# A change to a kernel

A Trainium2 kernel in Tile. Each change is traced through the code before it is run; then its result is given, and at the end why.

## The inputs

From the reference program:

~~~python
D_MODEL = 1024
BATCH = 1
SEQ = 1024
DEPTH = 2
GRID_W = 64
CTX_LEN = 256
FOURIER_W = D_MODEL // 4
FOURIER_GC = 64
FOURIER_GROUPS = FOURIER_W // FOURIER_GC
DIFF_HD = 64
DIFF_VD = 2 * DIFF_HD
DIFF_HEADS = (D_MODEL - FOURIER_W) // DIFF_VD
QK_W = DIFF_HEADS * 2 * DIFF_HD
V_W = DIFF_HEADS * DIFF_VD
EVEN_IN_W = FOURIER_W + 2 * QK_W + V_W
DIFF_SCALE = DIFF_HD ** -0.5
Q_BLOCK = 128
ROPE_BASE = 10000.0
ROPE_FREQS = DIFF_HD // 4
S5_W = D_MODEL // 2
S5_GC = 16
S5_GROUPS = S5_W // S5_GC
S5_STATE = 64
GMLP_W = D_MODEL // 2
GMLP_GC = 128
GMLP_GROUPS = GMLP_W // GMLP_GC
CHUNK = 128
ODD_IN_W = S5_W + 2 * GMLP_W
MIX_W = D_MODEL
FFN_W = 4 * D_MODEL
LN_EPS = 1e-5
ALPHA = (2 * DEPTH) ** 0.25
BETA = (8 * DEPTH) ** -0.25
N_EVEN = (DEPTH + 1) // 2
N_ODD = DEPTH // 2
kernel_name = 'hybrid_fourier_diffattn_s5_gmlp_diffusion_trunk'
_first_inputs = setup_inputs
_narrow_inputs = setup_inputs
~~~

The reference program's inputs, by name, type and shape:

~~~text
x: float32 [1, 1024, 1024]
c: float32 [1, 1024]
ctx: float32 [1, 256, 1024]
c_ctx: float32 [1024]
w_mod: float32 [2, 1024, 6144]
b_mod: float32 [2, 6144]
w_out: float32 [2, 1024, 1024]
b_out: float32 [2, 1024]
ln_mix_g: float32 [2, 1024]
ln_mix_b: float32 [2, 1024]
w_ffn1: float32 [2, 1024, 4096]
b_ffn1: float32 [2, 4096]
w_ffn2: float32 [2, 4096, 1024]
b_ffn2: float32 [2, 1024]
ln_ffn_g: float32 [2, 1024]
ln_ffn_b: float32 [2, 1024]
w_in_ab: float32 [1, 1024, 2560]
lam_q1: float32 [1, 64]
lam_k1: float32 [1, 64]
lam_q2: float32 [1, 64]
lam_k2: float32 [1, 64]
subln_g: float32 [1, 128]
w_in_cd: float32 [1, 1024, 1536]
s5_lam_re: float32 [1, 2, 32, 64]
s5_lam_im: float32 [1, 2, 32, 64]
s5_log_dt: float32 [1, 2, 32]
s5_b_re: float32 [1, 2, 32, 64, 16]
s5_b_im: float32 [1, 2, 32, 64, 16]
s5_c_re: float32 [1, 2, 32, 16, 64]
s5_c_im: float32 [1, 2, 32, 16, 64]
s5_d: float32 [1, 512]
w_glu: float32 [1, 512, 512]
b_glu: float32 [1, 512]
w_sp: float32 [1, 4, 128, 128]
b_sp: float32 [1, 4, 128]
~~~

## The kernel

This version passes the check below. Parts that the changes do not touch are left out, as marked.

~~~python
import math
from contextlib import ExitStack
from itertools import islice
import numpy as np
import concourse.bass as bass
import concourse.tile as tile
from concourse import mybir
import concourse._compat as _compat
def _warn_once_fixed(msg, *args, **kwargs):
    kwargs.pop("level", None)
_compat.warn_once_per_call_stack = _warn_once_fixed
_compat.log.warn_once_per_call_stack = _warn_once_fixed
# ... lines 13 to 20 left out
OP = mybir.AluOpType
# ... lines 22 to 25 left out
L = 1024
LC = 256
NT = 10
# ... lines 29 to 35 left out
def consts():
# ... lines 37 to 42 left out
    cf = np.stack([c, c], axis=2).reshape(L, 64)
    sf = np.stack([-s, s], axis=2).reshape(L, 64)
    rope = np.stack([cf, sf], axis=1).reshape(128, 8, 2, 64)
# ... lines 46 to 62 left out
class Prog:
    def __init__(self, tc, A, ctx, stop=None):
        self.tc, self.nc, self.A, self.ctx, self.stop = tc, tc.nc, A, ctx, stop
        self.nq = 0
    def pool(self, name, bufs=1, side=None, space=None, ctx=None):
        kw = dict(name=name, bufs=bufs)
        if side:
            kw["side"] = side
        if space is not None:
            kw["space"] = space
        if space is not DR:
            kw["reuse_waits"] = "tile"
        return (ctx or self.ctx).enter_context(self.tc.tile_pool(**kw))
    def dma(self, out, in_):
# ... lines 77 to 87 stand in the diff
            nc.scalar.activation(out, in_, AF.Copy)
        elif eng == "v":
            nc.vector.tensor_copy(out, in_)
        else:
            nc.gpsimd.tensor_scalar(out, in_, 1.0, 0.0, op0=OP.mult, op1=OP.add)
    def lo(self, eng, out, in_, hi):
        e = self.nc.vector if eng == "v" else self.nc.gpsimd
        e.tensor_tensor(out, in_, hi.bitcast(F32), op=OP.subtract)
    def split(self, hi, lo, in_, eh="a", el="v"):
        self.hi(eh, hi, in_)
        self.lo(el, lo, in_, hi)
    def rsqrt_(self, out, var, tmp):
        nc = self.nc
        nc.scalar.activation(tmp, var, AF.Sqrt, bias=self.eps)
# ... lines 102 to 111 left out
    def setup(self):
        nc, A = self.nc, self.A
        self.cst = self.pool("cst")
        self.dram = self.pool("dram", space=DR)
        c = self.cst
# ... lines 117 to 146 left out
    def mod_pe(self, l, c0, wp, pp):
        nc, A = self.nc, self.A
        ps = [pp.tile([128, 512], F32, name="mps", bufs=4) for _ in range(4)]
        for kt in range(8):
            w = wp.tile([128, 2048], F32, name="wm", bufs=3)
# ... lines 152 to 154 left out
            for b in range(4):
                nc.tensor.matmul(ps[b][:2], self.sil[:, kt], w[:, b * 512:(b + 1) * 512], start=kt == 0, stop=kt == 7)
        row = wp.tile([2, 2048], F32, name="mrow", bufs=1)
        for b in range(4):
            nc.scalar.activation(row[:, b * 512:(b + 1) * 512], ps[b][:2], AF.Copy)
# ... lines 160 to 165 left out
    def xn(self, pool, x, bufs=3):
        mv = self.ln_stats(pool, x)
        xn = pool.tile([128, 1024], F32, name="xn", bufs=bufs)
        self.nc.vector.tensor_scalar(xn, x, mv[:, 0:1], mv[:, 3:4], op0=OP.subtract, op1=OP.mult)
        return xn
    def p0(self):
        nc, A, tc = self.nc, self.A, self.tc
        self.hTc = ExitStack()
        hp = self.pool("hT", side="left", ctx=self.hTc)
        self.hTh = hp.tile([128, 8, TOK], F32R, name="hTh")
        self.hTl = hp.tile([128, 8, TOK], F32R, name="hTl")
        self.foc = ExitStack()
        fp = self.pool("fo", side="right", ctx=self.foc)
        with ExitStack() as c:
            p = self.pool("p0", side="right", ctx=c)
            pp = self.pool("p0p", space=PS, ctx=c)
            raw = {}
            wm = {}
            order = (0, 1, 2, 3, 4, 5, 6, 7, 8, 9)
            def load_x(j):
# ... lines 186 to 188 left out
                raw[j] = x
# ... lines 190 to 196 left out
            lp = p.tile([64, 2], F32, name="lp")
            le = p.tile([128, 2], F32, name="le")
            ps = [pp.tile([128, 512], F32, name="mps", bufs=4) for _ in range(4)]
            def mod_k(kt):
                for b in range(4):
                    nc.tensor.matmul(ps[b][:2], self.sil[:, kt], wm[kt, b // 2][:, b % 2 * 512:b % 2 * 512 + 512], start=kt == 0, stop=kt == 7)
# ... lines 203 to 257 left out
        nc, A = self.nc, self.A
# ... lines 259 to 272 left out
    def fourier(self):
        nc, A = self.nc, self.A
        with ExitStack() as c:
# ... lines 276 to 280 left out
            def channels(j):
                ps = pp.tile([128, 512], F32, name="zps", bufs=3)
# ... lines 283 to 294 left out
            def rows(a, P):
# ... lines 296 to 301 left out
                def mirror():
                    lo = 1 if a == 0 else 0
# ... lines 304 to 358 left out
            for a in range(2):
                ps = pp.tile([128, 256], F32, name="P", bufs=4)
# ... lines 361 to 370 left out
        w = self.WR[h, q] = self.aw.tile([128, 2, 384], F32, name="wr", bufs=2)
# ... lines 372 to 374 left out
    def split_w(self, h, q):
        wh = self.aw.tile([128, 2, 384], F32R, name="wh", bufs=4)
        wl = self.aw.tile([128, 2, 384], F32R, name="wl", bufs=4)
        self.W[h, q] = wh, wl
        self.split(wh, wl, self.WR[h, q], "a", WLO)
    def attention(self):
        nc, A = self.nc, self.A
        with ExitStack() as c:
# ... lines 383 to 386 left out
            sub = p.tile([128, 128], F32, name="sub")
# ... lines 388 to 396 left out
            def build_c(h):
                kh = p.tile([128, 2, LC], F32R, name="kch", bufs=2)
                kl = p.tile([128, 2, LC], F32R, name="kcl", bufs=2)
                K = KR[h].rearrange("p j c a d -> p j c (a d)")
# ... lines 401 to 406 left out
            def build_k(h, cc):
# ... lines 408 to 410 left out
                K = KR[h].rearrange("p j c a d -> p j c (a d)")
# ... lines 412 to 440 left out
            def score(s, cc):
# ... lines 442 to 445 left out
                if cc == 0:
                    s.B = pp.tile([128, 2, LC], F32, name="B", bufs=1)
# ... lines 448 to 496 left out
                s.on = p.tile([128, 128], F32, name="on", bufs=1)
# ... lines 498 to 519 left out
            def z_out(h, j, z):
# ... lines 521 to 529 left out
                cf = rope[:, j, None, 0].to_broadcast([128, 4, 64])
# ... lines 531 to 543 left out
            N = len(seq)
# ... lines 545 to 551 left out
            def part(n, h, i, o):
# ... lines 553 to 605 left out
        p, A = self.py, self.A
# ... lines 607 to 612 left out
        nc, A = self.nc, self.A
# ... lines 614 to 617 left out
            self.wo.append([p.tile([128, 4, 1024], F32R, name=f"wo{z}") for z in "hl"])
# ... lines 619 to 631 left out
    def mod_rows(self, l, p, pp, tag, bufs, j0=0, j1=48):
# ... lines 633 to 643 left out
    def small(self, p):
        return p.tile([128, 8], F32, name="sc", bufs=6)
    def rstd(self, o):
        self.nc.scalar.activation(o, o, AF.Sqrt, bias=self.eps, scale=1.0 / 1024)
        self.nc.vector.reciprocal(o, o)
    def add_res(self, t, src, res, sc, G=None, eng="v"):
# ... lines 650 to 655 left out
    def post(self, t, g, b, scr, sc, tmp=None):
        nc = self.nc
        V = nc.vector
        V.tensor_scalar(sc[:, 1:2], sc[:, 0:1], -1.0 / 1024, None, op0=OP.mult)
        nc.scalar.activation(scr, t, AF.Square, bias=sc[:, 1:2], accum_out=sc[:, 2:3])
# ... lines 661 to 669 left out
    def norm_stats(self, t, scr, sc):
        nc = self.nc
        V = nc.vector
        V.tensor_scalar(sc[:, 5:6], sc[:, 4:5], -1.0 / 1024, None, op0=OP.mult)
        nc.scalar.activation(scr, t, AF.Square, bias=sc[:, 5:6], accum_out=sc[:, 6:7])
# ... lines 675 to 682 left out
    def gate_rows(self, p, l, j0, s, bias, G=None, GB=None, by=1 / ALPHA):
        G = G if G is not None else p.tile([128, 1024], F32, name="G", bufs=1)
# ... lines 685 to 687 left out
        self.nc.gpsimd.tensor_tensor(GB, G, GB, op=OP.mult)
# ... lines 689 to 691 left out
    def h_group(self, p, pp, xns, oh, ol, vi, sc, sh, tag="tps", ef="v", el="v", th="hf"):
        nc = self.nc
        n = len(xns) * 128
        for kt in range(8):
# ... lines 696 to 709 left out
    def p2(self):
        nc, A = self.nc, self.A
        self.h2c, self.h2cc, self.pxc = ExitStack(), ExitStack(), ExitStack()
        hp = self.pool("h2x", side="right", ctx=self.h2c)
        self.h2 = {0: (hp.tile([128, 8, L], F32R, name="h2h"), hp.tile([128, 8, L], F32R, name="h2l"))}
        m = self.modT[0]
        cx, cp, co, ct = self.pxc, ExitStack(), ExitStack(), ExitStack()
        px = self.pool("p2x", side="right", ctx=cx)
        po = self.pool("p2o", side="right", space=PS, ctx=co)
        pp = self.pool("p2p", side="left", space=PS, ctx=cp)
# ... lines 720 to 745 left out
        def hg(a, pp=pp, tag="tps"):
# ... lines 747 to 755 left out
        def prod(j):
# ... lines 757 to 763 left out
            for kt in range(8):
                h, l = yt[j, kt // 4]
                wh, wl = self.wo[kt // 4]
                for n in range(2):
                    ns = slice(n * 512, (n + 1) * 512)
# ... lines 769 to 793 left out
        self.ffw = self.ff_weights(0)
        self.ffw[1](0, 0)
        self.accc = ExitStack()
        self.acc = self.pool("acc", side="left", ctx=self.accc).tile([128, NT, 1024], F32, name="acc")
# ... lines 798 to 804 left out
    def ff_psum(self, i):
        self.ffp = (self.ffp if i else ()) + (self.pool(f"ffp{i}", side="left", space=PS, ctx=self.ffc),)
    def ff_weights(self, l, G2=None):
        nc, A = self.nc, self.A
        w1v = A["w_ffn1"][l].rearrange("(k p) n -> p k n", p=128)
        cf, self.ffc = ExitStack(), ExitStack()
        p = self.pool("ffw", side="left", ctx=cf)
        W1, W2 = {}, {}
        def pair(k, q=None):
            return [(q or p).tile([128, 512], F32R, name=f"{k}{z}", bufs=4 if q else 3) for z in "hl"]
        def load(i, f, el="v", raw=None, to=None):
            for q in range(2):
                w = raw[q] if raw else p.tile([128, 4, 128], F32, name="w1r", tag="wr", bufs=4)
                if not raw:
                    self.dma(w, w1v[:, q * 4:q * 4 + 4, f * 128:(f + 1) * 128])
                W1[i, q] = pair("w1", to)
                self.split(*W1[i, q], w.rearrange("p k n -> p (k n)"), "a", el)
            for q in range(2):
                w = p.tile([128, 512], F32, name="w2r", tag="wr", bufs=4)
                d = self.dma(w, A["w_ffn2"][l, f * 128:(f + 1) * 128, q * 512:q * 512 + 512])
                if i == 0:
                    self.last = d
                if G2 is not None:
                    nc.gpsimd.tensor_tensor(w, w, G2[:, q * 512:q * 512 + 512], op=OP.mult)
                W2[i, q] = pair("w2", to)
                self.split(*W2[i, q], w, "a", el)
        return cf, load, W1, W2, p, pair
    def ffn(self, l, jobs, hook, preset=False, late=99, last=()):
        nc, A = self.nc, self.A
        acc = self.acc
        b1 = self.cst.tile([128, 32], F32, name=f"b1{l}")
        self.dma(b1, A["b1T"][l])
        ch = [(*self.h2[0], 0, 512, 0), (*self.h2[0], 512, 1024, 4)]
        ch.append((0, 0, 0, 256, 8))
        _, load, W1, W2, _, _ = self.ffw
        p = self.pool("ff", side="left", ctx=self.ffc)
        if l:
            self.ff_psum(0)
        self.ff_psum(1)
        pp, pq = self.ffp
        AH = {}
        N = len(jobs)
        fresh = set() if preset else set(range(NT))
        def ff1(i, c):
            f = (jobs[i][0] if i < N else last[i - N])
            hh, hl, s0, s1, t0 = ch[c] if c < 2 else (*self.h2[1], *ch[c][2:])
            n = s1 - s0
            ps = pp.tile([128, 512], F32, name="f1", bufs=2)
            for kt in range(8):
                wh, wl = (w[:, kt % 4 * 128:kt % 4 * 128 + 128] for w in W1[i, kt // 4])
                self.mm3(ps[:, :n], wh, wl, hh[:, kt, s0:s1], hl[:, kt, s0:s1], kt == 0, kt == 7)
                if n == 512:
                    hook(i, p, pp, kt)
            a = p.tile([128, 512], F32, name="a", bufs=2)
            nc.scalar.activation(a[:, :n], ps[:, :n], AF.Relu, bias=b1[:, f:f + 1])
            nc.gpsimd.tensor_tensor(a[:, :n], a[:, :n], a[:, :n], op=OP.mult)
            k = "" if n == 512 else "c"
            AH[i, c] = [p.tile([128, n], F32R, name=z + k, bufs=4 if n == 512 else 2) for z in ("ah", "al")]
            self.split(*AH[i, c], a[:, :n])
        def ff2(i, j, ks=None, ps=None):
            c = j // 4
            end = i == N
            ts = slice(j * 128 - ch[c][4] * 128, j * 128 - ch[c][4] * 128 + 128)
            ps = ps or [None, None]
            ks = ks or (range(N, N + len(last)) if end else (i,))
            for n in range(2):
                if ps[n] is None:
                    ps[n] = pq.tile([128, 512], F32, name="f2", bufs=5)
                for k in ks:
                    ah, al = AH[k, c]
                    self.mm3(ps[n], ah[:, ts], al[:, ts], *W2[k, n], not end or k == N, not end or k == N + len(last) - 1)
            if end and ks[-1] < N + len(last) - 1:
                return ps
            for n in range(2):
                ns = slice(n * 512, (n + 1) * 512)
                if j in fresh:
                    nc.scalar.activation(acc[:, j, ns], ps[n], AF.Copy)
                elif end:
                    if n == 0:
                        self.sc[j] = self.small(self.cst)
                    nc.vector.scalar_tensor_tensor(acc[:, j, ns], acc[:, j, ns], 1.0, ps[n], op0=OP.mult, op1=OP.add,
                                                   accum_out=self.sc[j][:, 5 * n:5 * n + 1])
                else:
                    nc.vector.tensor_tensor(acc[:, j, ns], acc[:, j, ns], ps[n], op=OP.add)
            fresh.discard(j)
        tiles = lambda i: [j for c in jobs[i][1] for j in range(ch[c][4], ch[c][4] + (ch[c][3] - ch[c][2]) // 128)]
        for i in range(N):
            if i + 1 < N:
                load(i + 1, jobs[i + 1][0], "v" if i + 1 < late else "p")
            todo = tiles(i - 1) if i else []
            cs = jobs[i][1]
            for k, c in enumerate(cs):
                ff1(i, c)
                hook(i, p, pp)
                for j in todo[len(todo) * k // len(cs):len(todo) * (k + 1) // len(cs)]:
                    ff2(i - 1, j)
                    hook(i, p, pp)
            if i == N - 1 and last:
                load(N, last[0])
        if last:
            hook(N, p, pp)
            todo = tiles(N - 1)
            for k in range(len(last)):
                if k + 1 < len(last):
                    load(N + k + 1, last[k + 1], to=self.lastp)
                ff1(N + k, 0)
                for j in todo[len(todo) * k // len(last):len(todo) * (k + 1) // len(last)]:
                    ff2(N - 1, j)
            ff1(N, 1)
            for j in range(4):
                ff2(N, j)
                hook(N + 1 + j, p, pp)
            for k in range(1, len(last)):
                ff1(N + k, 1)
            part = {j: ff2(N, j, range(N, N + len(last) - 1)) for j in LT}
            for j in range(4, 8):
                ff2(N, j, *((range(N + len(last) - 1, N + len(last)), part[j]) if j in part else ()))
                hook(N + 1 + j, p, pp)
            return p, pp, pq
        for j in tiles(N - 1):
# ... lines 925 to 930 stand in the diff
        def fin(b, ac):
            for _ in range(wait):
                yield
            z = pp.tile([128, 4, 2], F32, name=zt[0], bufs=zt[1])
            for j in range(4):
                for s_ in range(streams):
                    nc.tensor.matmul(z[:, j, s_:s_ + 1], ac[s_][:, j * 128:(j + 1) * 128], self.ones[:, 0:1], start=True, stop=True)
            js = slice(4 * b, 4 * b + 4)
            o = self.modT[l][:, js, 0:streams]
            nc.vector.tensor_tensor(o, z[:, :, 0:streams], self.bmod[:, l, js, None].to_broadcast([128, 4, streams]), op=OP.add)
            if b in (2, 3, 8, 9):
                nc.vector.tensor_scalar(o, o, 1.0, None, op0=OP.add)
        for b in blocks:
            ac = [p.tile([128, 512], F32, name="mac", tag=mt[0], bufs=mt[1]) for s_ in range(streams)]
            for kt in range(8):
                w = p.tile([128, 512], F32, name="wm", tag=wt[0], bufs=wt[1])
                self.dma(w, A["w_mod"][l, kt * 128:(kt + 1) * 128, b * 512:(b + 1) * 512])
                for s_ in range(streams):
# ... lines 949 to 953 left out
                    elif kt == 0:
# ... lines 955 to 957 left out
                next(last, None)
                yield
            last = fin(b, ac)
            if not wait:
                next(last, None)
                yield
        for _ in last:
            yield
    def ffn0(self):
        nc, A = self.nc, self.A
        m, m1, acc = self.modT[0], self.modT[1], self.acc
        K = KT0
        jobs = [(0, (0, 1)), (1, (0, 1, 2)), (0, (2,))] + [(f, (0, 1, 2)) for f in range(2, 32 - K)] + [(f, (2, 0)) for f in range(32 - K, 32)] + [(f, (1,)) for f in range(32 - K, 32)]
        iB = 33
        at = []
        x = 9
        for n, d, gap in PACE:
            x += gap
            for _ in range(n):
                at.append(int(x))
                x += d
        parts = {x: at.count(x) for x in at}
        st = dict(n=0, fl=None, fs=None, tail=None, hc=None)
        c0 = ExitStack()
        T = self
        def hcols(a):
            if a < 8:
                return self.cols(self.h2[0], a * 128)
            o = [lambda kt, t=t: t[:, kt].rearrange("k (t c) -> k c t", t=8) for t in self.h2[1]]
            return (*o, lambda z: z.rearrange("k (c t) -> k c t", t=8))
        def hg(a, tag, ef, el, pp):
            s = int(a >= 8)
            return self.h_group(st["p0"], pp, [acc[:, a], acc[:, a + 1]], *hcols(a), m1[:, 8:16, s], m1[:, 0:8, s], tag, ef, el)
        def rows(s):
            p = st["p0"]
            st["G"] = p.tile([128, 1024], F32, name="G", bufs=1)
            self.mod_row(st["G"], 0, 40, s)
        def post(j, eng):
# ... lines 996 to 998 left out
            t = acc[:, j]
            sc = self.small(self.cst)
# ... lines 1001 to 1006 left out
        def tail_a(pp):
            p = st["p0"] = self.pool("t0", side="right", ctx=c0)
# ... lines 1009 to 1013 left out
        def hook(i, p, pp, mid=None):
            if mid is not None:
# ... lines 1016 to 1021 left out
            if i == 1 and not st["hc"]:
                self.pxc.close()
                hp = self.pool("h2c", side="right", ctx=self.h2cc)
                self.h2[1] = (hp.tile([128, 8, LC], F32R, name="h2ch"), hp.tile([128, 8, LC], F32R, name="h2cl"))
                st["hc"] = self.h_group(p, pp, [acc[:, 8], acc[:, 9]], *self.cols(self.h2[1], 0), m[:, 32:40, 1], m[:, 24:32, 1], "ms", th="a")
# ... lines 1027 to 1030 left out
            if i == 0:
                for _ in self.h2l:
# ... lines 1033 to 1035 left out
            if st["fl"] is None and 0 < i < iB:
                st["fs"] = ExitStack()
                q = self.pool("fs", side="left", ctx=st["fs"])
                def fill():
                    yield from self.s5_setup(q, pp)
                    yield from self.mod_v(1, range(4), 2, q, pp, ("s5k", 3), ("q", 6), ("ms", 1), eng=ME)
                    yield from self.mod_v(1, range(4, MF), 1, q, pp, ("s5k", 3), ("q", 6), ("ms", 1), eng=ME2)
                st["fl"] = fill()
            if i < iB:
                for _ in range(parts.get(n, 0)):
# ... lines 1046 to 1081 left out
            ws[kt] = pair("w1" if tag == "w" else "w2") if tag != "a" else [p.tile([128, 512], F32R, name=z, bufs=4) for z in ("ah", "al")]
            self.split(*ws[kt], w)
        p, pp, pq = self.ffn(0, jobs, hook, late=LATE)
        for kt, tag in ((5, "w"), (6, "x"), (7, "x")):
            ws_load(kt, p, tag)
        hq = st["tail"]["hg"]
        for _ in hq:
# ... lines 1089 to 1091 left out
            z = pq.tile([128, 512], F32, name="f2", bufs=5)
# ... lines 1093 to 1121 left out
        for _ in hq:
# ... lines 1123 to 1127 left out
        for _ in hq:
# ... lines 1129 to 1137 left out
        for kt in range(NPRE):
# ... lines 1139 to 1147 left out
    def mixer1(self):
        nc, A = self.nc, self.A
        V, G = nc.vector, nc.gpsimd
        acc, m1 = self.acc, self.modT[1]
        hh, hl = self.h2[0]
# ... lines 1153 to 1178 left out
        pp = self.pool("mp", space=PS, ctx=cp)
# ... lines 1180 to 1183 left out
                w = (p or pw).tile([128, 512], F32, name="wr", bufs=4 if p else 2)
# ... lines 1185 to 1187 left out
            h = pw.tile([128, 512], F32R, name="wh", bufs=10)
            l = pw.tile([128, 512], F32R, name="wl", bufs=10)
# ... lines 1190 to 1248 left out
        def half_out(j, W, res, px):
# ... lines 1250 to 1258 left out
            for n in range(2):
# ... lines 1260 to 1264 left out
                ns = slice(n * 512, n * 512 + 512)
# ... lines 1266 to 1326 left out
        def load(g):
            if g >= 32:
                return
            wt = p.tile([128, 2, 3, 64], F32, name="wt", bufs=2)
            self.dma(wt, self.wst[:, :, g].rearrange("r p x c -> p r x c"))
            tb = p.tile([128, 2, 2, 160], F32, name="tb", bufs=2)
            for hf in range(2):
                self.dma(tb[hf * 64:hf * 64 + 64], self.tabd[:, g].rearrange("(r p) x s -> p r x s", r=2))
            ot = p.tile([128, 2, 2, 128], F32, name="ot", bufs=3)
            self.dma(ot, self.od[:, :, g].rearrange("r p x n -> p r x n"))
            mt = p.tile([128, 128], F32, name="mt", bufs=3)
            self.dma(mt, self.md[:, g])
            T[g] = [wt, tb, ot, mt]
# ... lines 1340 to 1392 left out
        for g in range(32):
# ... lines 1394 to 1399 left out
            load(g + 2)
# ... lines 1401 to 1405 left out
        for _ in fl:
            pass
        M(99)
        cs.close()
        cy2.close()
        res = self.acc
        pg = self.pool("gl", side="right", ctx=self.gc)
        gx = pg.tile([128, 8, L], F32R, name="gx")
        hl = pg.tile([128, 8, L], F32R, name="h3")
        cg = ExitStack()
        gT = self.pool("gT", side="right", ctx=cg).tile([128, 4, L], F32, name="gT")
        cw = ExitStack()
        p = self.pool("wg", side="left", ctx=cw)
# ... lines 1419 to 1422 left out
        for k in range(4):
            w = pw.tile([128, 512], F32, name="wr", bufs=2)
            self.dma(w, A["w_glu"][0, k * 128:(k + 1) * 128])
            self.split(wg[0][:, k], wg[1][:, k], w)
        for hf in range(2):
            for k in range(4):
# ... lines 1429 to 1431 left out
                s = slice(hf * 512, hf * 512 + 512)
# ... lines 1433 to 1435 left out
                self.lo("v", gx[:, 4 + k, s], gT[:, k, s], gx[:, k, s])
        WO = {}
        kn = iter([(k, n) for k in range(4) for n in range(2)])
        for hf in range(2):
            s = slice(hf * 512, hf * 512 + 512)
            for m in range(4):
                z = pp.tile([128, 512], F32, name="z", bufs=3)
                ms = slice(m * 128, m * 128 + 128)
                for k in range(4):
                    self.mm3(z, wg[0][:, k, ms], wg[1][:, k, ms], gx[:, k, s], gx[:, 4 + k, s], k == 0, k == 3)
# ... lines 1446 to 1449 left out
                nc.scalar.activation(sg, z, AF.Sigmoid, bias=bg[:, m:m + 1])
                V.tensor_tensor(gT[:, m, s], gT[:, m, s], sg, op=OP.mult)
        M(99)
        cw.close()
        cp.close()
        cc.close()
        self.h2 = {0: (hl, gx)}
        m = m1
        c2, cy, cq = ExitStack(), ExitStack(), ExitStack()
        p = self.pool("q2", side="right", ctx=c2)
        py = self.pool("qy", side="right", ctx=cy)
        pp = self.pool("q2p", space=PS, ctx=cq)
# ... lines 1462 to 1465 left out
        G2 = self.Gr
        GB2 = p.tile([128, 1024], F32, name="GB2")
        xn, sc = {}, {}
        def split(j):
            yh = py.tile([128, 4, 128], F32R, name="yth", bufs=2)
            yl = py.tile([128, 4, 128], F32R, name="ytl", bufs=2)
            js = slice(j * 128, j * 128 + 128)
            nc.scalar.activation(yh, gT[:, :, js], AF.Copy)
            self.lo("p", yl, gT[:, :, js], yh)
            return yh, yl
# ... lines 1476 to 1482 left out
        def hg(a, pp, tag):
            return self.h_group(p, pp, [xn[a], xn[a + 1]], *self.cols((hl, gx), a * 128), m[:, 32:40, 0], m[:, 24:32, 0], tag)
        hq = iter(())
        yt = split(0)
        for j in range(8):
            nx = split(j + 1) if j < 7 else None
            o = pp.tile([128, 1024], F32, name="o", bufs=2)
            for k in range(4):
                for n in range(2):
                    self.mm3(o[:, n * 512:n * 512 + 512], yt[0][:, k], yt[1][:, k], *WO[k, n], k == 0, k == 3)
                    next(hq, None)
            yt = nx
            sc[j] = self.small(self.cst)
            self.add_res(res[:, j], o, res[:, j], sc[j])
            if j == 0:
                self.gate_rows(p, 1, 40, 0, A["b_ffn2"][1], G2, GB2, 1)
            if j < 4:
                post(j)
            if j in (4, 6):
                hq = hg(j - 4, pp, "tps")
        raw = [py.tile([128, 4, 128], F32, name="w1r", tag="yt" + z, bufs=2) for z in "hl"]
        for q in range(2):
            self.dma(raw[q], A["w_ffn1"][1].rearrange("(k p) n -> p k n", p=128)[:, q * 4:q * 4 + 4, 0:128])
        for _ in hq:
            pass
        cq.close()
# ... lines 1509 to 1515 stand in the diff
        def fin(j, k, parts=1):
            p = st["p"]
            t = res[:, j]
            s = self.sc[j]
            scr = p.tile([128, 1024], F32, name="scr", bufs=2)
            V.tensor_scalar(s[:, 0:1], s[:, 0:1], s[:, 5:6], None, op0=OP.add)
            V.tensor_scalar(s[:, 1:2], s[:, 0:1], -1.0 / 1024, None, op0=OP.mult)
            nc.scalar.activation(scr, t, AF.Square, bias=s[:, 1:2], accum_out=s[:, 2:3])
            self.rstd(s[:, 2:3])
            out = A["out"].rearrange("o (p j) d -> (o p) j d", j=8)[:, j]
            c = 1024 - k
            if k:
                a = slice(c, 1024)
                V.tensor_scalar(s[:, 3:4], s[:, 1:2], s[:, 2:3], None, op0=OP.mult)
                nc.scalar.activation(t[:, a], t[:, a], AF.Identity, bias=s[:, 3:4], scale=s[:, 2:3])
# ... lines 1531 to 1536 left out
        def hook(i, p, pp, mid=None):
            if mid not in (None, 1, 5):
                return
            if i in (2, 4) and i != st["h"]:
                st["h"] = i
                for _ in st["hq"]:
                    pass
                st["hq"] = hg(i + 2, pp, "ms")
            new = mid is None and i != st["i"]
            st["k"] = 0 if new else st["k"] + (mid is None)
            if i < K1 and (mid or st["k"] in HK):
                next(st["hq"], None)
            if mid:
                return
            st["i"] = i
            if new:
                for j in {0: (4, 5), 1: (6, 7)}.get(i, ()):
                    post(j)
                if i == K1:
# ... lines 1556 to 1565 stand in the diff
                    st["b"] = q.tile([128, 1024], F32, name="lb")
# ... lines 1567 to 1580 stand in the diff
        V, G = nc.vector, nc.gpsimd
        MAG = 12582912.0
        P = p.tile([128, 24, 32], F32, name="s5p")
        SL = dict(raw=(0, 3), dt=(3, 1), t1=(4, 1), t2=(5, 1), t3=(6, 1), k=(7, 1), ab=(8, 2), em=(10, 2), ex=(12, 2), t4=(14, 2), k2=(16, 2),
                  be=(18, 1), rh=(19, 1), rl=(20, 1), Fr=(21, 1), Fi=(22, 1), x=(8, 1), x2=(9, 1), sh=(14, 1), chh=(15, 1),
                  sn=(16, 1), cm=(17, 1), Th=(18, 1), Tl=(23, 1), nFi=(3, 1))
        def S(name, n=1):
            i, n = SL[name]
            return P[:, i] if n == 1 else P[:, i:i + n]
        def ts(o, a, s1, o1, s2=None, o2=None):
            if s2 is None:
                V.tensor_scalar(o, a, s1, None, op0=o1)
            else:
                V.tensor_scalar(o, a, s1, s2, op0=o1, op1=o2)
        def stt(o, a, s_, b, o1, o2):
            V.scalar_tensor_tensor(o, a, s_, b, op0=o1, op1=o2)
        tt = lambda o, a, b, op: V.tensor_tensor(o, a, b, op=op)
        M, AD, SU = OP.mult, OP.add, OP.subtract
        def rnd(o, a, grid=MAG):
            ts(o, a, grid, AD)
            ts(o, o, grid, SU)
        def expm1(x, em, two, ki, t, k, n):
            ts(x, x, -90.0, OP.max, 89.0, OP.min)
            ts(k, x, 1.4426950408889634, M)
            rnd(k, k)
            ts(k, k, -127.0, OP.max)
            stt(x, k, -0.693359375, x, M, AD)
            stt(x, k, 2.12194440e-4, x, M, AD)
            ts(t, x, 1.0 / 5040, M)
            for c in (720, 120, 24, 6, 2, 1):
                stt(t, t, 1.0 / c, x, AD, M)
            ts(k, k, 127.0, AD, 8388608.0, M)
            V.tensor_copy(ki, k)
            V.tensor_copy(two, ki.bitcast(F32))
            tt(t, t, two, M)
            ts(k, two, 1.0, SU)
            tt(em, t, k, AD)
            tt(two, t, two, AD)
        I = p.tile([128, 64], I32, name="s5i")
        q = lambda n: p.tile([128, n], F32, name="s5q", tag="q", bufs=6)
        raw = S("raw", 3)
        self.dma(raw, A["s5p"])
        re, im, dt = raw[:, 0], raw[:, 1], S("dt")
        t1, t2, t3 = S("t1"), S("t2"), S("t3")
        V.tensor_copy(t1, raw[:, 2])
        expm1(t1, t2, dt, I[:, 0:32], t3, S("k"), 32)
        yield
        ab, em, ex = S("ab", 2), S("em", 2), S("ex", 2)
        tt(ab[:, 0], re, dt, M)
        ts(ab[:, 1], ab[:, 0], 8.0, M)
        fl = lambda a: a.rearrange("p a b -> p (a b)")
        expm1(fl(ab), fl(em), fl(ex), I, fl(S("t4", 2)), fl(S("k2", 2)), 64)
        be, k, rh, rl = S("be"), S("k"), S("rh"), S("rl")
        tt(be, im, dt, M)
        ts(k, be, 1.0 / (2 * math.pi), M)
        rnd(k, k)
        stt(t1, k, -6.28125, be, M, AD)
        C2 = 2029.0 / 1048576
        ts(t2, k, C2, M)
        tt(rh, t1, t2, SU)
        tt(t1, t1, rh, SU)
        tt(t1, t1, t2, SU)
        stt(rl, k, -(2 * math.pi - 6.28125 - C2), t1, M, AD)
        yield
        x, x2, sh, chh = S("x"), S("x2"), S("sh"), S("chh")
        tt(x, rh, rl, AD)
        ts(x, x, 0.5, M)
        tt(x2, x, x, M)
        ts(sh, x2, 1.0 / math.factorial(13), M)
# ... lines 1650 to 1652 left out
        ts(chh, x2, -1.0 / math.factorial(14), M)
        for n in (12, 10, 8, 6, 4, 2):
            stt(chh, chh, (-1.0) ** (n // 2) / math.factorial(n), x2, AD, M)
        ts(chh, chh, 1.0, AD)
# ... lines 1657 to 1659 left out
        tt(sn, sh, chh, M)
        ts(sn, sn, 2.0, M)
        tt(cm, sh, sh, M)
        ts(cm, cm, -2.0, M)
        ts(t1, cm, 1.0, AD)
        tt(PW[:, 0, 1], ex[:, 0], t1, M)
        tt(PW[:, 1, 1], ex[:, 0], sn, M)
        tt(t2, em[:, 0], t1, M)
        tt(t2, t2, cm, AD)
        Fr, Fi = S("Fr"), S("Fi")
        li = PW[:, 1, 1]
        tt(t1, re, re, M)
        tt(t3, im, im, M)
        tt(t1, t1, t3, AD)
        V.reciprocal(t1, t1)
        tt(Fr, t2, re, M)
        tt(t3, li, im, M)
        tt(Fr, Fr, t3, AD)
        tt(Fr, Fr, t1, M)
        tt(Fi, li, re, M)
        tt(t3, t2, im, M)
        tt(Fi, Fi, t3, SU)
        tt(Fi, Fi, t1, M)
        yield
        Th, Tl = S("Th"), S("Tl")
        K = 8 / (2 * math.pi)
        Kh = 163.0 / 128
        rnd(t1, rh, 1.5 * 2 ** 12)
        tt(t2, rh, t1, SU)
        tt(t2, t2, rl, AD)
        ts(t2, t2, K, M)
        stt(t2, t1, K - Kh, t2, M, AD)
        ts(t1, t1, Kh, M)
        rnd(t3, t1)
        tt(t1, t1, t3, SU)
# ... lines 1695 to 1720 left out
        ps = pp.tile([128, 4, 128], F32, name="ms", bufs=1)
# ... lines 1722 to 1733 left out
        NP = q(576).rearrange("p (x e g) -> p x e g", x=2, e=9)
# ... lines 1735 to 1795 left out
        for gq in range(8):
            gs = slice(gq * 4, gq * 4 + 4)
            pr = []
            for r in range(2):
                c2 = p.tile([128, 2, 4, 16], F32, name="s5c", bufs=1)
                for hf in range(2):
                    self.dma(c2[hf * 64:hf * 64 + 64], A["s5cP"][:, :, r, gs])
                bx = p.tile([128, 2, 4, 16], F32, name="s5b", bufs=1)
                self.dma(bx, A["s5bP"][:, :, r, gs])
                bu = p.tile([128, 2, 4, 16], F32, name="s5bu", bufs=1)
                bb = p.tile([128, 4, 16], F32, name="s5bb", bufs=1)
                fb = lambda z: z[:, r, gs, None].to_broadcast([128, 4, 16])
# ... lines 1808 to 1819 left out
                self.dma(self.od[r, :, gs, 0], n4(o1)[:, :, 1 - r:9 - r].rearrange("p g e i -> p g (e i)"))
# ... lines 1821 to 1824 left out
                self.dma(self.od[r, :, gs, 1], n4(o2).rearrange("p g e i -> p g (e i)"))
                yield
                ps = pp.tile([16, 4, 8, 16], F32, name="ms", bufs=1)
                for g in range(4):
                    nc.tensor.matmul(ps[:, g].rearrange("p e i -> p (e i)"), bb[:, g], n4(o1)[:, g, r:8 + r].rearrange("p e i -> p (e i)"),
                                     start=True, stop=True)
                if r == 0:
                    rr = q(512).rearrange("p (g e i) -> p g e i", g=4, e=8)[0:16]
                    nc.scalar.activation(rr, ps, AF.Copy)
                else:
                    rv = q(512).rearrange("p (g e i) -> p g e i", g=4, e=8)[0:16]
                    nc.scalar.activation(rv, ps, AF.Copy)
                    self.dma(self.rrd[gs, :, 0:7].rearrange("g i e k -> i g (e k)"), rv[:, :, 0:7].rearrange("i g e k -> i g (e k)"))
# ... lines 1838 to 1842 left out
                    self.dma(self.rrd[gs, :, 7:15].rearrange("g i e k -> i g (e k)"), rr.rearrange("i g e k -> i g (e k)"))
                    for t in range(8):
                        self.dma(self.md[t * 16:t * 16 + 16, gs], self.rrd[gs, :, 7 - t:15 - t].rearrange("g i e k -> i g (e k)"))
                yield
ORD = ("S0 U2+ T0 w0 d M0 l2 U0 w1 T1 U1 X0 V0 l3 k0 T2 U2 k1 X1 a V1 t V2 1 q P d+ 3 C S0+ Q T0+",
       "w2 w3 2 M0 1 U0 1 V0 P t 1 S1- 2 X0 Q 1 q 1 X1 3 C",
       "S0 T0 S1 U0 m 1 M0 T1 V0 1 M1 U1 T2 T1- U2 V1 m d 1 d+ X0 V2 t q 1 V1- X1 2 C P Q 1 S0+ 1",
       "T0 U0 S1 T1 1 V0 U1 T2 V1 l0 M0 l1 U2 M1 X0 m 1 c 2 V2 1 X1 S1+ t q 1 C 1 P Q 1",
       "S0 T0 U0 M0 d T1 U1 X1 V0 T2 U2 V1 V2 X0 P C t q Q k0 k1 S0+ a T0+ d+ t+",
       "U0 q V0 d+ W M0 X0 P X1 W C Q W",
       "S0 t T0 M0 S1 M1 q U0 d+ W T1 U1 V0 X0 V1 T1- X1 T2 C S0+ M0+ U2 V2 P Q",
       "T0 U0 S1 T1 M1 U1 T2 X0 V0 X1 V1 U2 C V2 P Q T0+",
       "U0 T1 V0 U1 T2 V1 U2 V2 P Q")
ORDERED = {mybir.EngineType.DVE, mybir.EngineType.Activation, mybir.EngineType.Pool}
NH = 6
MODS = 2
WLO = "v"
KT0 = 8
# ... lines 1861 to 1868 stand in the diff
XB = 3
PE_ = 'pvvp'
HM = (1, 5)
HN = (0, 1, 3)
LATE = 37
MF = 4
ME = 'pp'
ME2 = 'p'
WOP = (2, 2, 1, 1, 1, 1, 0, 0)
WOE = 'p'
MQ = 1
MB = 11
MP = (3,) * 14 + (2,) * 9 + (0,) * 5 + (2,) * 4
SPO = {(7, 0): 0, (7, 1): 1, (7, 2): 2, (7, 3): 3}
# ... lines 1883 to 1885 left out
def build(tc, A, stop=None):
    with ExitStack() as ctx:
# ... lines 1888 to 1891 left out
        if stop == "s5set":
            with ExitStack() as c:
                p = P.pool("ff", side="left", ctx=c)
                pp = P.pool("ffp", space=PS, ctx=c)
                for _ in P.s5_setup(p, pp):
# ... lines 1897 to 1906 left out
        P.atc.close()
        if stop == "attn":
            A["dbg"]["yd"] = P.yd
            P.pyc.close()
            P.woc.close()
            return P
        P.p2()
        if stop == "p2":
            A["dbg"]["x1d"] = P.x1d
            hd = P.dram.tile([128, 8, TOK], F32, name="hd")
            tc.nc.sync.dma_start(hd[:, :, 0:L], P.h2[0][0].bitcast(F32))
            tc.nc.sync.dma_start(hd[:, :, L:TOK], P.h2[1][0].bitcast(F32))
            A["dbg"]["hd"] = hd
            P.h2cc.close()
            P.h2c.close()
            return P
        P.ffn0()
        if stop == "ffn0":
            A["dbg"]["x2d"] = P.x2d
            P.accc.close()
            P.ffw[0].close()
            P.h2c.close()
# ... lines 1929 to 1933 left out
def arrange(inputs):
    f = lambda a: np.ascontiguousarray(a)
    I = {k: np.asarray(v) for k, v in inputs.items()}
    out = consts()
    for k in ("x", "ctx", "w_mod", "w_in_ab", "w_out", "b_out", "ln_mix_g", "ln_mix_b", "w_ffn1", "w_ffn2", "b_ffn2", "ln_ffn_g", "ln_ffn_b", "w_in_cd", "w_glu"):
# ... lines 1939 to 1941 left out
    out["b1T"] = f(I["b_ffn1"].reshape(2, 32, 128).transpose(0, 2, 1))
# ... lines 1943 to 1963 left out
    arrays, A = {}, {}
    for name, a in arrange(inputs).items():
        arrays[f"in_{name}_dram"] = a
        A[name] = nc.dram_tensor(f"in_{name}_dram", a.shape, mybir.dt.from_np(a.dtype), kind="ExternalInput").ap()
# ... lines 1968 to 1972 left out
~~~

## The check

Each version is built for the chip and then run in the instruction-level simulator with its race detector on. The run must end, and the outputs must be finite and agree with the reference within bounds. A version can fail by a data race, a semaphore race, a deadlock, NaN or inf, wrong values, a read of memory that it has not written, or a refusal by the build. The simulator fills memory that was never written with NaN and refuses most reads of bytes that still belong to an earlier tile. Tile gives a tile its slot at its first write; tiles of one tag take their slots in the order in which the code first writes them, while other ready work may be reordered; a deadlock over slots is found when the kernel is built. The race detector takes semaphore waits and drains, with what follows from them, as order. Queue order serves between TensorE's matmuls and transposes, except in the row-tile case below; on another engine it does not order a compute instruction's write after an earlier compute instruction's read, whatever the distance. It also counts as data races, when nothing orders them, two engines on one PSUM bank and 32-partition quadrant, reads included; two matmuls from different row tiles of one tiling mode into one bank and quadrant; and two Pool instructions in which different Q7 cores both read or both write the same 16 partitions, the cores being counted from each operand's start partition. A wait on an engine's compute instruction covers its earlier compute instructions. Most reads of SBUF or PSUM bytes last written under another tensor's name are refused, padding included.

## Change 1, to the kernel above

~~~diff
--- before.py
+++ after.py
@@ -77,11 +77,11 @@
         return self.nc.sync.dma_start(out, in_)
     def behind(self):
         return self.tc.issue_after(self.last.ins)
-    def mm3(self, out, ah, al, bh, bl, first=True, last=True):
+    def mm3(self, out, ah, al, bh, bl, first=True, last=True, **kw):
         m = self.nc.tensor.matmul
-        m(out, ah, bh, start=first, stop=False)
-        m(out, ah, bl, start=False, stop=False)
-        m(out, al, bh, start=False, stop=last)
+        m(out, ah, bh, start=first, stop=False, **kw)
+        m(out, ah, bl, start=False, stop=False, **kw)
+        m(out, al, bh, start=False, stop=last, **kw)
     def hi(self, eng, out, in_):
         nc = self.nc
         if eng == "a":
@@ -925,6 +925,204 @@
             ff2(N - 1, j)
             hook(N, p, pp)
         return p, pp, pq
+    def ffs_weights(self, l, G2=None):
+        nc, A = self.nc, self.A
+        w1v = A["w_ffn1"][l].rearrange("(k p) n -> p k n", p=128)
+        cf, self.ffc = ExitStack(), ExitStack()
+        p = self.wp = self.pool("ffw", side="left", ctx=cf)
+        W1, W2 = {}, {}
+        def unit(tag="wr", bufs=4, p=p):
+            return p.tile([128, 512], F32, name=tag, bufs=bufs)
+        def parts(u, tag, el, p=p, n=WB):
+            h, l = (p.tile([128, 512], F32R, name=tag + z, bufs=n) for z in "hl")
+            self.split(h, l, u, "a", el)
+            return h, l
+        def load1(i, f, raw=None, p=p):
+            for q in range(2):
+                if raw:
+                    W1[i, q] = parts(raw[q].rearrange("p k n -> p (k n)"), "w1", LO1[q])
+                    continue
+                u = unit()
+                self.dma(u.rearrange("p (k n) -> p k n", k=4), w1v[:, q * 4:q * 4 + 4, f * 128:(f + 1) * 128])
+                W1[i, q] = parts(u, "w1", LO1[q], p)
+        def raw2(f, q, u):
+            self.dma(u, A["w_ffn2"][l, f * 128:(f + 1) * 128, q * 512:q * 512 + 512])
+            if G2 is not None:
+                nc.gpsimd.tensor_tensor(u, u, G2[:, q * 512:q * 512 + 512], op=OP.mult)
+            return u
+        def load2(i, f, p=p):
+            for q in range(2):
+                W2[i, q] = parts(raw2(f, q, unit()), "w2", "v", p)
+        def load_pair(i, fs):
+            pool = self.pairs
+            b11, b12, b21, b22 = (raw2(f, q, unit(f"b{k}{q}", 1, pool)) for k, f in enumerate(fs) for q in range(2))
+            sub = lambda o, a, b, e: (nc.gpsimd if e == "p" else nc.vector).tensor_tensor(o, a, b, op=OP.subtract)
+            t1, t2, t4 = (unit(t, 1, pool) for t in ("t1", "t2", "t4"))
+            sub(t1, b12, b11, SUB2[0])
+            sub(b12, b22, b12, SUB2[1])
+            sub(t2, b22, t1, SUB2[2])
+            sub(t4, b21, t2, SUB2[3])
+            for m, u in ((1, b11), (6, t2), (7, b12), (4, t4), (5, t1), (3, b22), (2, b21)):
+                W2[i, -m] = lambda u=u, m=m: parts(u, "w2", LO2[m], pool, 3)
+        return cf, load1, load2, load_pair, W1, W2
+    def ffs(self, l, jobs, hook, last):
+        nc, A = self.nc, self.A
+        acc = self.acc
+        b1 = self.cst.tile([128, 32], F32, name=f"b1{l}")
+        self.dma(b1, A["b1T"][l])
+        hh, hl = self.h2[0]
+        _, load1, load2, load_pair, W1, W2 = self.ffw
+        p = self.pool("ff", side="left", ctx=self.ffc)
+        self.ff_psum(0)
+        self.ff_psum(1)
+        pp, pq = self.ffp
+        AU, AH = {}, {}
+        N = len(jobs)
+        isp = lambda i: i < N and isinstance(jobs[i][0], tuple)
+        def lo_of(u, el, p=p, n=4):
+            h, lo = (p.tile([128, 512], F32R, name="a" + z, bufs=n) for z in "hl")
+            self.split(h, lo, u, "a", el)
+            return h, lo
+        def ff1(i, c, k=0, whole=False):
+            f = jobs[i][0] if i < N else last[i - N]
+            f = f[k] if isinstance(f, tuple) else f
+            w = (i, k) if isp(i) else i
+            ps = pp.tile([128, 512], F32, name="f1", bufs=2)
+            for kt in range(8):
+                wh, wl = (w_[:, kt % 4 * 128:kt % 4 * 128 + 128] for w_ in W1[w, kt // 4])
+                self.mm3(ps, wh, wl, hh[:, kt, c * 512:c * 512 + 512], hl[:, kt, c * 512:c * 512 + 512], kt == 0, kt == 7)
+                hook(i, p, pp, kt)
+            a = self.pairs.tile([128, 512], F32, name=f"a{c}{k}", bufs=1) if isp(i) else p.tile([128, 512], F32, name="a", bufs=2)
+            nc.scalar.activation(a, ps, AF.Relu, bias=b1[:, f:f + 1])
+            nc.gpsimd.tensor_tensor(a, a, a, op=OP.mult)
+            if isp(i):
+                AU[i, c, k] = a
+            else:
+                AH[i, c] = lo_of(a, "v")
+        def left(i):
+            a11, a21, a12, a22 = (AU[i, c, k] for k in range(2) for c in range(2))
+            s1, s2, s4 = (self.pairs.tile([128, 512], F32, name=t, bufs=1) for t in ("s1", "s2", "s4"))
+            tt = lambda o, a, b, op, e: (nc.gpsimd if e == "p" else nc.vector).tensor_tensor(o, a, b, op=op)
+            tt(s1, a21, a22, OP.add, SUB1[0])
+            tt(s2, s1, a11, OP.subtract, SUB1[1])
+            tt(a21, a11, a21, OP.subtract, SUB1[2])
+            tt(s4, a12, s2, OP.subtract, SUB1[3])
+            for m, u in ((1, a11), (6, s2), (7, a21), (4, a22), (5, s1), (3, s4), (2, a12)):
+                AH[i, -m] = lambda u=u, m=m: lo_of(u, "v", self.pairs, 3)
+        G = {}
+        CH = {1: ("A", 1, 0, 0), 6: ("A", 0, 0, 1), 7: ("A", 0, 4, 1), 4: ("A", 0, 4, 0), 5: ("B", 1, 4, 1), 3: ("B", 0, 0, 1), 2: ("C", 1, 0, 0)}
+        def product(i, m):
+            bank, new, t0, n = CH[m]
+            for t in (AH, W2):
+                if callable(t[i, -m]):
+                    t[i, -m] = t[i, -m]()
+            (ah, al), (wh, wl) = AH[i, -m], W2[i, -m]
+            ns = slice(n * 512, n * 512 + 512)
+            for j in range(4):
+                if new:
+                    G[bank, j] = pq.tile([128, 512], F32, name="f2", bufs=5)
+                g = G[bank, j]
+                ts = slice(j * 128, j * 128 + 128)
+                self.mm3(g, ah[:, ts], al[:, ts], wh, wl, bool(new), True, skip_group_check=not new)
+                nc.vector.tensor_tensor(acc[:, t0 + j, ns], acc[:, t0 + j, ns], g, op=OP.add)
+        def ahead(i, ms):
+            for m in ms:
+                for t in (AH, W2):
+                    if callable(t[i, -m]):
+                        t[i, -m] = t[i, -m]()
+        def ff2(i, j, ks=None, ps=None):
+            c = j // 4
+            end = i == N
+            ts = slice(j % 4 * 128, j % 4 * 128 + 128)
+            ps = ps or [None, None]
+            ks = ks or (range(N, N + len(last)) if end else (i,))
+            for n in range(2):
+                if ps[n] is None:
+                    ps[n] = pq.tile([128, 512], F32, name="f2", bufs=5)
+                for k in ks:
+                    ah, al = AH[k, c]
+                    self.mm3(ps[n], ah[:, ts], al[:, ts], *W2[k, n], not end or k == N, not end or k == N + len(last) - 1)
+            if end and ks[-1] < N + len(last) - 1:
+                return ps
+            for n in range(2):
+                ns = slice(n * 512, (n + 1) * 512)
+                if end:
+                    if n == 0:
+                        self.sc[j] = self.small(self.cst)
+                    nc.vector.scalar_tensor_tensor(acc[:, j, ns], acc[:, j, ns], 1.0, ps[n], op0=OP.mult, op1=OP.add,
+                                                   accum_out=self.sc[j][:, 5 * n:5 * n + 1])
+                else:
+                    nc.vector.tensor_tensor(acc[:, j, ns], acc[:, j, ns], ps[n], op=OP.add)
+        def load(i, part=None):
+            if i >= N:
+                load1(i, last[i - N], p=part or self.wp)
+                load2(i, last[i - N], part or self.wp)
+            elif isp(i):
+                if part in (None, 0):
+                    load1((i, 0), jobs[i][0][0])
+                if part in (None, 1):
+                    load1((i, 1), jobs[i][0][1])
+                    load_pair(i, jobs[i][0])
+            else:
+                if i:
+                    load1(i, jobs[i][0])
+                load2(i, jobs[i][0])
+        def first(i):
+            if isp(i):
+                return [(0, 0), (1, 0), (1, 1), (0, 1)]
+            return [(c, 0) for c in jobs[i][1]]
+        def second(i, n):
+            if i < 0:
+                return [[] for _ in range(n + 1)]
+            if isp(i):
+                g = {4: ((1,), (6,), (7,), (4, 5), (3, 2)), 1: ((1,), (6, 7, 4, 5, 3, 2))}[n]
+                return [[lambda m=m: product(i, m) for m in x] for x in g]
+            t = [j for c in jobs[i][1] for j in range(4 * c, 4 * c + 4)]
+            return [[]] + [[lambda j=j: ff2(i, j) for j in t[len(t) * k // n:len(t) * (k + 1) // n]] for k in range(n)]
+        load(0)
+        for i in range(N):
+            fs = first(i)
+            gs = second(i - 1, len(fs))
+            if i + 1 < N:
+                load(i + 1, 0)
+            for g in gs[0]:
+                g()
+            for k, (c, b) in enumerate(fs):
+                ff1(i, c, b)
+                hook(i, p, pp)
+                if isp(i) and k == len(fs) - 1:
+                    left(i)
+                if k == max(0, len(fs) // 2 - 1) and i + 1 < N and isp(i + 1):
+                    load(i + 1, 1)
+                for g in gs[k + 1]:
+                    g()
+                    hook(i, p, pp)
+            if isp(i):
+                ahead(i, (1, 6))
+            if i == N - 1:
+                load(N)
+        hook(N, p, pp)
+        gs = second(N - 1, 1)
+        for g in gs[0]:
+            g()
+        ff1(N, 0)
+        for g in gs[1]:
+            g()
+        self.prc.close()
+        ff1(N, 1)
+        lp = self.pool("wl", side="right", ctx=self.prc)
+        for k in range(1, len(last)):
+            load(N + k, lp)
+            ff1(N + k, 0)
+        for j in range(4):
+            ff2(N, j)
+            hook(N + 1 + j, p, pp)
+        for k in range(1, len(last)):
+            ff1(N + k, 1)
+        part = {j: ff2(N, j, range(N, N + len(last) - 1)) for j in LT}
+        for j in range(4, 8):
+            ff2(N, j, *((range(N + len(last) - 1, N + len(last)), part[j]) if j in part else ()))
+            hook(N + 1 + j, p, pp)
     def mod_v(self, l, blocks, streams, p, pp, wt, mt, zt, wait=4, eng="vv"):
         nc, A = self.nc, self.A
         last = iter(())
@@ -1509,7 +1707,7 @@
         self.wc.close()
         K1, K2 = KT1
         A_, B_, F_ = (0,), (1,), (0, 1)
-        jobs = [(f, A_) for f in range(K1)] + [(f, B_) for f in range(K1)] + [(f, F_) for f in range(K1, 32 - K2)]
+        jobs = [(f, A_) for f in range(K1)] + [(f, B_) for f in range(K1)] + [(f, F_) for f in range(K1, 32 - K2 - NP * 2)] + [((f, f + 1), F_) for f in range(32 - K2 - NP * 2, 32 - K2, 2)]
         N = len(jobs)
         st = dict(i=-1, h=-1, k=0, hq=iter(()))
         ct = ExitStack()
@@ -1556,10 +1754,10 @@
                     for _ in st["hq"]:
                         pass
                     c2.close()
-                if i == N - 1:
                     cg.close()
-                    self.lastp = self.pool("wl", side="right", ctx=ct)
-                if i == N:
+                    self.prc = ExitStack()
+                    self.pairs = self.pool("ffx", side="right", ctx=self.prc)
+                if i == N + 1:
                     q = st["p"] = self.pool("t1", side="right", ctx=ct)
                     st["g"] = q.tile([128, 1024], F32, name="lg")
                     self.row(st["g"], A["ln_ffn_g"][1])
@@ -1567,14 +1765,15 @@
                     self.row(st["b"], A["ln_ffn_b"][1])
             if i > N:
                 fin(i - N - 1, FIN[i - N - 1])
-        self.ffw = self.ff_weights(1, G2)
+        self.ffw = self.ffs_weights(1, G2)
         self.ffw[1](0, jobs[0][0], raw=raw)
         cy.close()
         self.sc = {}
-        self.ffn(1, jobs, hook, True, last=tuple(range(32 - K2, 32)))
+        self.ffs(1, jobs, hook, tuple(range(32 - K2, 32)))
         self.ffc.close()
         self.ffw[0].close()
         ct.close()
+        self.prc.close()
         self.gc.close()
     def s5_setup(self, p, pp):
         nc, A = self.nc, self.A
@@ -1861,8 +2060,14 @@
 EV = ({2: 8, 5: 9, 9: 0, 12: 1, 16: 2, 20: 3}, {18: 8, 26: 0, 34: 2})
 PACE1 = (4, 3, 3) * 9 + (1,) * 5
 PACE = ((7, 4, 0), (24, 5, 0), (33, 3, 12), (35, 2.7, 0))
-KT1 = (6, 3)
+KT1 = (6, 2)
 LT = (4, 5)
+NP = 12
+WB = 3
+LO1 = "vp"
+LO2 = {m: "v" for m in range(1, 8)}
+SUB1 = "pppp"
+SUB2 = "pppp"
 F0 = 3
 NPRE = 4
 ZE = 'papvap'
~~~

### Trace

1. Hunks in order.
 - `mm3` takes `**kw` and passes it to its three matmuls.
 - `ffs_weights`/`ffs` are new. Tags: `wr` (4), `w1h/l` and `w2h/l` (WB=3) in `ffw`; `a`, `ah/al` in `ff`; `a{c}{k}`, `s1/s2/s4`, `b{k}{q}`, `t1/t2/t4` (1 each) and `w2h/l`, `ah/al` (3) in the right pool `ffx`; PSUM `f1` (2), `f2` (5).
 - `jobs` gains pairs `((f, f+1), F_)`.
 - The hook closes `cg` at `K1`, opens `ffx` there, and opens `t1` at `N + 1`.
 - The call site uses `ffs_weights`/`ffs` and closes `prc` after `ct`.
 - Constants: `KT1 = (6, 2)`, NP=12, WB=3.

2. `mm3`: callers without keywords are unaffected. `product` passes `skip_group_check=not new`. That this is a matmul keyword is shown by no printed line.

3. Jobs: A for f=0..5, B for f=0..5, `range(6, 32 - 2 - 24)` is empty, and pairs (6,7)...(28,29) are 12 jobs. N=24, and `last`=(30,31). Every f of 0..31 is covered once for both chunks. Closed.

4. Is the seven-product algebra right? `AU` enumerates k outside c, giving a11, a21, a12, a22 as unpacked; `raw2` enumerates k outside q, giving b11, b12, b21, b22.
 - Left: s1=a21+a22, s2=s1-a11, a21:=a11-a21 (after s1), s4=a12-s2.
 - Right: t1=b12-b11, b12:=b22-b12 (after t1), t2=b22-t1, t4=b21-t2, the negated Winograd T4.
 - Bank A: P1 goes to C11; P1+P6 to C12; +P7 to C22; -P4 to C21. Bank B: P5 goes to C22, P5+P3 to C12. Bank C: P2 goes to C11.
 - C11=P1+P2, C12=P1+P6+P5+P3, C21=P1+P6+P7-P4, C22=P1+P6+P7+P5. These are the Winograd sums. `CH` offsets t0=0/4 and n=0/1 match.

5. Does accumulation after a read keep its partial sum? Product 6 uses `start=False` on a bank whose product 1 used `start=True`. The Trainium skill's PSUM page says a matmul without `first_mm` adds where the bit is set, that Vector reads and writes leave bits alone, and that a synchronised mid-group read is allowed. No other group opens in that bank while the `f2` tile lives, since one [128,512] fp32 tile fills 2 KiB. The VectorE read and the next matmul are ordered by the tile dependency. Closed.

6. `f2` slots: A takes 4 of 5 through product 4; B then takes the spare and the slots freed by A; C follows B. No other `f2` tile interleaves, because `ff1` uses `f1`. At the end `part` holds 2x2=4 tiles for j=4,5, consumed before j=6. No cycle.

7. Single-buffer tags: can a new tile wait for an old reader that waits for it?
 - In job 13, the second `ff1` (c=1,k=0) writes new `a10` before the code reaches `product(12, 7)`, whose `lo_of` reads old `a10`. That reader needs an `ah` slot: order 1, 6, 7 in three slots, the third still unused in job 12 (in later pair jobs it is freed by product 2 of the job before). It does not need the new `a10`. The relu waits and the reader proceeds.
 - New `a11` waits for m=4's split, whose slot comes from product 1. New `a01` waits for m=2's, whose slot comes from product 4. PE keeps going: the fourth `ff1` needs the `f1` slot freed by the second relu, which needs only m=7's split.
 - `left(13)` writes new `s4` before m=3's split of job 12 in code; m=3 needs product 7's slot, not the new `s4`.
 Would strict program order on ScalarE make this hang? In the passing `ffn`, `load(i + 1)`'s second `w1h` write precedes `ff1(i, 0)` in code and needs `W1[i, 0]` free after the third chunk, whose `f1` slot needs the first relu. Strict order would hang there too, so ready work does move past a blocked first write. Closed.

8. `load_pair(i + 1)` is emitted in job i, before `ahead(i)` and the products of i read old `b`/`t` tiles. New b00 waits for m=1's split, b01 for 7, t1 for 5, t2 for 6, t4 for 4, b11 for 3, b10 for 2. None of these needs a tile of `load_pair(i + 1)`. `w2h` is taken in the order 1,6,7,4,5,3,2, each freed by its product. No cycle.

9. `w1` in pairs: four h tiles per job in three slots. The fourth, `((i,1),1)`, waits for `((i,0),0)`, last read by the second `ff1` of job i; that `ff1` needs only k=0 weights. `wr` follows the same order. Closed.

10. Keys and first accesses: `load1((i, 0), f)` stores `W1[(i, 0), q]`, and `ff1` reads `W1[w, kt // 4]` with w=(i,k). `W2[i, -m]` does not meet `W2[i, q]`. Job 0's W1 comes from the raw call, and `load(0)` then does only `load2`. `self.pairs` exists from hook 6; its first use is `load(12, 1)` in job 11. Second-half lists: job 12 takes j=4..7, one per quarter; after job 23 `second(23, 1)` runs all seven products. Closed.

11. Pool order: right side `gl`, `gT`, `q2`; at K1 `c2` then `cg` close and `ffx` opens. `prc` closes after the last product is emitted and is re-entered for `wl`; `t1` opens above it at hook N+1, and `ct` closes before `prc`. LIFO holds. `gT` has no printed reader after K1.

12. The tail: `AH[N,0]`, `[N,1]`, `[N+1,0]`, `[N+1,1]` fill four `ah` slots exactly. `ff2` starts at k==N and stops at N+1. `sc[j]` is written for n=0 and n=1 at columns 0 and 5, which `fin` reads. Closed.

13. Space: `ffx` is 14x2 + 12 + 12 = 52 KiB, beside `gl` 64, `acc` 32, `ffw` 32 and `ff` 20: 200 KiB plus `cst` and `Gr`. Before, the tail had 64+32+32+20 plus `wl` 32 and `t1` 16: 196 KiB plus the same. Growth over that printed peak is 4 KiB. The Trainium skill's figure is about 208 KiB usable after descriptor scratch; with the live 4 KiB gate row the new sum is 204 KiB plus `cst`. `cst` and `Gr`'s pool are left out; the total cannot be formed. Open.

14. Engines: subtractions and squares on Pool touch only SBUF; PSUM is read by ScalarE and VectorE, one PSUM input each. PSUM banks: `f1` 2, `ms` 1, `f2` 5 make 8. Rounding: hi/lo splits keep near-fp32 products, and the extra sums enlarge the error modestly.

15. Weighing: algebra, slots, keys and pool order close. The remaining risk is the build refusing for space (step 13). The riskiest new access is the accumulation into bank A after VectorE has read it, closed by `bool(new)` as the only start on that tile. The forecast is a pass.

Verdict before the run: it passes the check (chance of passing: 70 in 100).

### Result

The version passed the check. It also gave the right result on a Trainium2 chip.

## Why change 1 passed

A near version deadlocked:

~~~text
DeadlockException: Deadlock detected!
Tile w1h_28234 (needed by I-28236, InstActivation from kernel.py::88) is waiting for a slot of tag 'w1h' (without tag= or offset=, a tile's tag is its name) of pool 'ffw' (bufs=3); all of that tag's slots are held by w1h_28182, w1h_28188, w1h_28228.
Tile w2h_28248 (needed by I-28250, InstActivation from kernel.py::88) is waiting for a slot of tag 'w2h' (without tag= or offset=, a tile's tag is its name) of pool 'ffw' (bufs=3); all of that tag's slots are held by w2h_28195, w2h_28202, w2h_28241.
If the tiles on a line above must be live at the same time, raise bufs= for their tag or give some of them another tag.
[cut]
~~~

From that version to this one (the hunks that bear on the fault; 9 others are left out):

~~~diff
--- before.py
+++ after.py
@@ -930,13 +930,13 @@
         w1v = A["w_ffn1"][l].rearrange("(k p) n -> p k n", p=128)
         cf, self.ffc = ExitStack(), ExitStack()
-        p = self.pool("ffw", side="left", ctx=cf)
+        p = self.wp = self.pool("ffw", side="left", ctx=cf)
         W1, W2 = {}, {}
         def unit(tag="wr", bufs=4, p=p):
             return p.tile([128, 512], F32, name=tag, bufs=bufs)
-        def parts(u, tag, el):
-            h, l = (p.tile([128, 512], F32R, name=tag + z, bufs=WB) for z in "hl")
+        def parts(u, tag, el, p=p, n=WB):
+            h, l = (p.tile([128, 512], F32R, name=tag + z, bufs=n) for z in "hl")
             self.split(h, l, u, "a", el)
             return h, l
-        def load1(i, f, raw=None):
+        def load1(i, f, raw=None, p=p):
             for q in range(2):
                 if raw:
@@ -945,5 +945,5 @@
                 u = unit()
                 self.dma(u.rearrange("p (k n) -> p k n", k=4), w1v[:, q * 4:q * 4 + 4, f * 128:(f + 1) * 128])
-                W1[i, q] = parts(u, "w1", LO1[q])
+                W1[i, q] = parts(u, "w1", LO1[q], p)
         def raw2(f, q, u):
             self.dma(u, A["w_ffn2"][l, f * 128:(f + 1) * 128, q * 512:q * 512 + 512])
@@ -951,12 +951,12 @@
                 nc.gpsimd.tensor_tensor(u, u, G2[:, q * 512:q * 512 + 512], op=OP.mult)
             return u
-        def load2(i, f):
+        def load2(i, f, p=p):
             for q in range(2):
-                W2[i, q] = parts(raw2(f, q, unit()), "w2", "v")
+                W2[i, q] = parts(raw2(f, q, unit()), "w2", "v", p)
         def load_pair(i, fs):
             pool = self.pairs
-            b11, b12, b21, b22 = (raw2(f, q, unit("w2", PB, pool)) for f in fs for q in range(2))
+            b11, b12, b21, b22 = (raw2(f, q, unit(f"b{k}{q}", 1, pool)) for k, f in enumerate(fs) for q in range(2))
             sub = lambda o, a, b, e: (nc.gpsimd if e == "p" else nc.vector).tensor_tensor(o, a, b, op=OP.subtract)
-            t1, t2, t4 = (unit("w2", PB, pool) for _ in range(3))
+            t1, t2, t4 = (unit(t, 1, pool) for t in ("t1", "t2", "t4"))
             sub(t1, b12, b11, SUB2[0])
             sub(b12, b22, b12, SUB2[1])
@@ -1056,6 +1056,6 @@
         def load(i, part=None):
             if i >= N:
-                load1(i, last[i - N])
-                load2(i, last[i - N])
+                load1(i, last[i - N], p=part or self.wp)
+                load2(i, last[i - N], part or self.wp)
             elif isp(i):
                 if part in (None, 0):
@@ -1103,15 +1103,16 @@
                 load(N)
         hook(N, p, pp)
-        gs = second(N - 1, len(last))
+        gs = second(N - 1, 1)
         for g in gs[0]:
             g()
-        for k in range(len(last)):
-            if k + 1 < len(last):
-                load(N + k + 1)
-            ff1(N + k, 0)
-            for g in gs[k + 1]:
-                g()
+        ff1(N, 0)
+        for g in gs[1]:
+            g()
         self.prc.close()
         ff1(N, 1)
+        lp = self.pool("wl", side="right", ctx=self.prc)
+        for k in range(1, len(last)):
+            load(N + k, lp)
+            ff1(N + k, 0)
         for j in range(4):
             ff2(N, j)
@@ -1773,4 +1774,5 @@
         self.ffw[0].close()
         ct.close()
+        self.prc.close()
         self.gc.close()
     def s5_setup(self, p, pp):
~~~

The easiest place to break is the weight slots of the tail, where `last` is (30, 31) and both jobs' weights are live together. `ff2(N, j)` reads `W2[N, n]` and `W2[N+1, n]` for every j up to 7, and `ff1(N, 1)` still reads `W1[N, *]`. Each job needs two `w1h` and two `w2h`: four of each, against `WB = 3`.

The near version loaded both jobs into `ffw`. Its message shows three `w2h` held and a fourth waiting. The ids fit, likely, `W2[N, 0]`, `W2[N, 1]`, `W2[N+1, 0]` and the waiting `W2[N+1, 1]`; the tiles are not named by job. `W2[N, 0]` is free only after j=7, but n=1 of each j needs `W2[N+1, 1]`, j=0's included. The near `parts` took no pool argument, so every split made through it drew on `ffw`. The `w1h` line has the same count.

In this version `lp = self.pool("wl", side="right", ctx=self.prc)` and `load(N + k, lp)` with `p=part or self.wp` give job N+1 its own pool, where it takes two of three slots. The pool follows the first `self.prc.close()`. The slot rule is the build's, stated in the message.

The trace in hindsight. The outcome was right, but the trace missed the main risk: step 12 counted only the four `ah` slots of the tail, and step 9 counted `w1` only for pairs. Nothing set four `w1h` and four `w2h` against `WB = 3`, so step 15's "slots" closed too early; the `wl` pool of this version was examined only for pool order (step 11), not for slots. Steps 7 and 8 did close the slots within pairs.

The result settles step 2's doubt about `skip_group_check` and step 13's open space sum, both of which rested on unprinted facts: the build accepted both. Step 5's accumulation after a VectorE read held in the simulator and, by the chip run, there too.

To carry over. When a Tile change moves the last jobs' weight loads, count per tag every tile that stays live until the final products against `bufs`, and check which pool each load takes its slots from.
